# A change to a kernel

A Trainium2 kernel in raw Bass for eight cores. Each change is traced through the code before it is run; then its result is given, and at the end why.

## The inputs

From the reference program:

~~~python
D_MODEL = 1024
BATCH = 2
SEQ = 8192
DEPTH = 1
MLA_HEADS = 8
MLA_Q_LORA = 256
MLA_KV_LORA = 128
MLA_NOPE_DIM = 64
MLA_ROPE_DIM = 32
MLA_V_DIM = 64
FOX_HEADS = 8
FOX_HEAD_DIM = 64
D_FF = 4 * D_MODEL
Q_BLOCK = 128
ROPE_THETA = 10000.0
NORM_EPS = 1e-6
MAX_POS_OFFSET = 1024
FORGET_BIAS_LO = 1.0
FORGET_BIAS_HI = 6.0
IN_SPLITS = (MLA_Q_LORA, MLA_KV_LORA, MLA_ROPE_DIM,
             FOX_HEADS * FOX_HEAD_DIM, FOX_HEADS * FOX_HEAD_DIM, FOX_HEADS * FOX_HEAD_DIM,
             FOX_HEADS, D_MODEL, D_MODEL)
D_IN = sum(IN_SPLITS)
FORGET_COL_START = sum(IN_SPLITS[:6])
kernel_name = "hybrid_mla_fox_gated_block"
def setup_inputs(seed: int = 0) -> dict:
    key = jax.random.key(seed)
    ks = jax.random.split(key, 20)
    L = DEPTH
    def w(k, shape, fan_in):
        return jax.random.normal(k, shape, jnp.float32) * fan_in ** -0.5
    def gain(k, shape):
        return 1.0 + 0.05 * jax.random.normal(k, shape, jnp.float32)
    x = jax.random.normal(ks[0], (BATCH, SEQ, D_MODEL), jnp.float32)
    offset = jax.random.randint(ks[1], (BATCH, 1), 0, MAX_POS_OFFSET, dtype=jnp.int32)
    positions = (offset + jnp.arange(SEQ, dtype=jnp.int32)[None, :]).astype(jnp.int32)
    b_in = 0.02 * jax.random.normal(ks[2], (L, D_IN), jnp.float32)
    forget_bias = jnp.linspace(FORGET_BIAS_LO, FORGET_BIAS_HI, FOX_HEADS, dtype=jnp.float32)
    b_in = b_in.at[:, FORGET_COL_START:FORGET_COL_START + FOX_HEADS].add(forget_bias)
    return {
        "x": x,
        "positions": positions,
        "ln_pre_mix": gain(ks[3], (L, D_MODEL)),
        "ln_post_mix": gain(ks[4], (L, D_MODEL)),
        "ln_pre_mlp": gain(ks[5], (L, D_MODEL)),
        "ln_post_mlp": gain(ks[6], (L, D_MODEL)),
        "w_in": w(ks[7], (L, D_MODEL, D_IN), D_MODEL),
        "b_in": b_in,
        "q_a_norm": gain(ks[8], (L, MLA_Q_LORA)),
        "w_uq": w(ks[9], (L, MLA_Q_LORA, MLA_HEADS * (MLA_NOPE_DIM + MLA_ROPE_DIM)), MLA_Q_LORA),
        "kv_a_norm": gain(ks[10], (L, MLA_KV_LORA)),
        "w_uk": w(ks[11], (L, MLA_KV_LORA, MLA_HEADS * MLA_NOPE_DIM), MLA_KV_LORA),
        "w_uv": w(ks[12], (L, MLA_KV_LORA, MLA_HEADS * MLA_V_DIM), MLA_KV_LORA),
        "w_o_mla": w(ks[13], (L, MLA_HEADS * MLA_V_DIM, D_MODEL), MLA_HEADS * MLA_V_DIM),
        "w_o_fox": w(ks[14], (L, FOX_HEADS * FOX_HEAD_DIM, D_MODEL), FOX_HEADS * FOX_HEAD_DIM),
        "w_out": w(ks[15], (L, D_MODEL, D_MODEL), D_MODEL),
        "w_ff1": w(ks[16], (L, D_MODEL, D_FF), D_MODEL),
        "w_ff2": w(ks[17], (L, D_FF, D_MODEL), D_FF),
    }
~~~

## The kernel

This version passes the check below. Parts that the changes do not touch are left out, as marked.

~~~python
import contextlib
import types
import numpy as np
import ml_dtypes
import concourse.bass as bass
import concourse.mybir as mybir
from concourse.bass_utils import run_bass_kernel_spmd
F32 = mybir.dt.float32
BF16 = mybir.dt.bfloat16
I32 = mybir.dt.int32
AF = mybir.ActivationFunctionType
ALU = mybir.AluOpType
S = 8192
D = 1024
# ... lines 15 to 23 stand in the diff
    __slots__ = ("writers", "readers", "gen_deps")
    def __init__(self, after=()):
        self.writers = list(after)
        self.readers = []
        self.gen_deps = list(after)
def _snap(f):
# ... lines 30 to 32 left out
    for c in f.__closure__:
        try:
            cells.append(types.CellType(c.cell_contents))
        except ValueError:
# ... lines 37 to 58 stand in the diff
        self.dma = dma
        self.cost = 0.0
# ... lines 61 to 66 stand in the diff
        self.dsem = None
        self.dval = 0
        self.dprev = None
class Prog:
    ENGS = ("pe", "act", "dve", "pool", "sp")
    NRING = 12
# ... lines 73 to 76 left out
        self.seg = 0
    def _add(self, eng, fn, reads, writes, dma, cow=(), track=True, n=None):
        i = Ins(eng, _snap(fn), dma)
        i.idx = len(self.ins)
        i.cost = _cost(eng, dma, n)
        i.seg = self.seg
        i.nosig = not track
        deps = {}
# ... lines 85 to 87 left out
        for t in writes:
            g = list(t.writers) + list(t.readers)
            for w in g:
                deps[w.idx] = w
            t.gen_deps = g
# ... lines 93 to 98 stand in the diff
            t.writers = [i]
            t.readers = []
        for t in cow:
            t.writers.append(i)
        deps.pop(i.idx, None)
# ... lines 104 to 109 stand in the diff
        return i
    def op(self, eng, fn, reads=(), writes=(), cow=(), track=True, n=None):
        return self._add(eng, fn, reads, writes, False, cow, track, n)
    def dma(self, q, fn, reads=(), writes=(), cow=()):
        return self._add(q, fn, reads, writes, True, cow)
    def reschedule(self, segs):
# ... lines 116 to 119 left out
        for sg in sorted(by_seg):
            lst = by_seg[sg]
            if sg in segs:
                lst = self._list_schedule(lst)
            new.extend(lst)
        self.ins = new
# ... lines 126 to 204 stand in the diff
                lasts[i.eng] = i
        dmas = [i for i in order if i.dma]
# ... lines 207 to 211 left out
    def barrier(self):
        lasts = [v for v in self.last.values() if v is not None]
        dmas = list(self.dmas_since_barrier)
# ... lines 215 to 223 left out
    def emit(self, sems):
# ... lines 225 to 237 left out
        for i in self.ins:
            if i.dma:
# ... lines 240 to 242 left out
                i.dsem = sems["ring"][i.eng][slot]
# ... lines 244 to 249 left out
        def run_engine(engname, eng):
            waited = {}
            for i in per_eng[engname]:
# ... lines 253 to 256 left out
                for d in deps:
                    if d.dma:
                        s, v = d.dsem, d.dval
                    else:
                        if d.eng == engname and not i.dma and engname == "pe":
                            continue
                        s, v = sems["cnt"][d.eng], d.signo
# ... lines 264 to 266 left out
                for key, (s, v) in need.items():
                    if waited.get(key, 0) >= v:
                        continue
                    eng.wait_ge(s, v)
                    waited[key] = v
# ... lines 272 to 274 left out
                if i.dma:
                    r.then_inc(i.dsem, 16)
# ... lines 277 to 279 left out
class Ring:
    def __init__(self, n):
        self.n = n
        self.toks = [Tok() for _ in range(n)]
        self.i = -1
    def next(self):
        self.i += 1
        k = self.i % self.n
        return k, self.toks[k]
def build_program(dbg=False):
    nc = bass.Bass("TRN2", target_bir_lowering=False)
    P = Prog()
    def din(name, shape, dt=F32):
        return nc.dram_tensor(name, list(shape), dt, kind="ExternalInput")
    def dscr(name, shape, dt):
        return nc.dram_tensor(name, list(shape), dt, kind="Internal")
    xb_h = din("xb", [S, D])
    xo_h = din("xo", [NOWN, D])
    posb_h = din("posb", [128, 64], I32)
    poso_h = din("poso", [128, 16], I32)
    sel_h = din("selT", [128, 32], BF16)
    mask_h = din("maskT", [128, 64], BF16)
    ropec_h = din("ropec", [128, 64])
# ... lines 303 to 310 left out
    w_fk_h = din("w_fk", [4, 128, 1024])
    w_fv_h = din("w_fv", [128, 8 * 512])
    w_fq_h = din("w_fq", [4, 128, 1024])
    w_cq_h = din("w_cq", [128, 8 * 256])
    w_g_h = din("w_g", [2048, 1024])
    w_uq_h = din("w_uq", [128, 2 * 768])
    w_uk_h = din("w_uk", [128, 512])
    w_uv_h = din("w_uv", [128, 512])
    w_om_h = din("w_o_mla", [128, 4 * D])
    w_of_h = din("w_o_fox", [128, 4 * D])
    w_out_h = din("w_out", [128, 8 * D])
    w_ff1_h = din("w_ff1", [128, 8 * DFF])
    w_ff2_h = din("w_ff2", [128, 32 * D])
    out_h = nc.dram_tensor("out", [NOWN, D], F32, kind="ExternalOutput")
    KTf = dscr("KTf", [512, S], BF16).ap()
    KFX = dscr("KFX", [48, S], BF16)
# ... lines 327 to 331 left out
    QFX = dscr("QFX", [48, NOWN], BF16)
    QTm = dscr("QTm", [8, 96, NOWN], BF16).ap()
    SG = dscr("SG", [2, 8, 128, NOWN], BF16).ap()
    OT = dscr("OT", [2, 512, NOWN], F32).ap()
    DEN = dscr("DEN", [4, 16, 512], F32)
# ... lines 337 to 345 stand in the diff
    t_Kf, t_Kx, t_Km, t_KR, t_Vf, t_Vm, t_Qf, t_Qx, t_Qm, t_SG, t_OT, t_DEN = [tok4() for _ in range(12)]
    xb, xo = xb_h.ap(), xo_h.ap()
# ... lines 348 to 356 left out
    with contextlib.ExitStack() as es0:
        sb0 = mk_alloc(es0)
        sems = {"cnt": {}, "ring": {}}
        for e in Prog.ENGS:
            sems["cnt"][e] = es0.enter_context(nc.semaphore("c_" + e))
            sems["ring"][e] = [es0.enter_context(nc.semaphore(f"r_{e}{k}")) for k in range(Prog.NRING)]
        ident = sb0("ident", [128, 128], BF16)
# ... lines 364 to 371 stand in the diff
            gt = sbx(name, [128, len(idxs), D], F32)
            tk = Tok(after)
            for k, gi in enumerate(idxs):
# ... lines 375 to 382 left out
        P.op("dve", lambda e: e.memset(cst[:, 1:2], 1.0), [t_cst], [t_cst])
        def rstd_from_ss(ss_ap, n_feat, reads, rs_out, tok_out):
# ... lines 385 to 391 stand in the diff
                act_acc[0] += act_share[0]
                eng = "act" if act_acc[0] >= 1.0 else "dve"
# ... lines 394 to 402 left out
        def normA(x_ap, x_tok, g_ap, g_tok, xn_t, ring):
            st, st_tok = new_stat()
# ... lines 405 to 433 left out
        NKV = 3
        NQ = 3
        KT = sbX("KT", [96, NKV, 2048], BF16)
        VV = sbX("VV", [128, NKV, 1040], BF16)
        QQ = sbX("QQ", [96, NQ, 512], BF16)
        k_toks = [Tok() for _ in range(NKV)]
# ... lines 440 to 546 left out
        def x_steps(j):
            out = []
            for u in range(16):
                groups = slot_groups(j)
                for gi, grp in enumerate(groups):
                    cols = sum(b[2] for bank in grp for b in bank)
                    def step(u=u, grp=grp, gi=gi, n=len(groups)):
                        qk_exp(j, u, grp, gi == 0, gi == n - 1)
                        if len(infl) > LAG:
                            pv()
                    out.append((2 * cols / 2.4, step))
            return out
# ... lines 559 to 561 left out
        def merge(xs, ys, delay=0.0, end=0.97, after_y=None):
# ... lines 563 to 580 left out
        sbY = mk_alloc(esY)
        XS = 4
        xt = sbY("xt", [128, XS, D], F32)
        xt_ring = Ring(XS)
        xn = sbY("xn", [128, 3, D], BF16)
        xn_ring = Ring(3)
        hT = sbY("hT", [128, 2, 8, 512], BF16)
        hT_toks = [[Tok() for _ in range(4)] for _ in range(2)]
# ... lines 589 to 607 stand in the diff
            normB(xn, xk, xtok, hT[:, p % 2, :, t * 128:(t + 1) * 128], hT_toks[p % 2][t])
        def wtile(name, shape):
            return sbY(name, shape, BF16), Tok()
        def wload(dst, src, tk):
            P.dma("pool", lambda e: e.dma_start(out=dst, in_=src), [], [], [tk])
        wC, t_wC = wtile("wC", [128, 8, 168])
        wfk, _ = wtile("wfk", [128, 4, 8, 128])
        t_wfk = [Tok() for _ in range(4)]
        wfv, t_wfv = wtile("wfv", [128, 8, 512])
        wuk, t_wuk = wtile("wuk", [128, 512])
        wuv, t_wuv = wtile("wuv", [128, 512])
        wfq, _ = wtile("wfq", [128, 4, 8, 128])
# ... lines 620 to 639 stand in the diff
        g_kv = sbY("g_kv", [128, 1], F32)
# ... lines 641 to 650 left out
        for _, h_, off, C_ in col_specs:
            P.dma("sp", lambda e: e.dma_start(out=rowt[r_:r_ + C_, :], in_=bass.AP(h_, off, [[128, C_], [1, 128]])), [], [], [t_rowt])
            colv.append((r_, C_))
            r_ += C_
# ... lines 655 to 662 stand in the diff
        b_fk, b_fq, b_g, g_kv, g_q = [colb[:, a:a + n_] for a, n_ in colv]
# ... lines 664 to 668 left out
        P.op("pool", lambda e: e.affine_select(out=triU[:], in_=onesm[:], pattern=[[1, 128]], compare_op=ALU.is_ge,
# ... lines 670 to 681 stand in the diff
        vmst = sbY("vmst", [128, 8, 260], BF16)
# ... lines 683 to 707 left out
        kfst = sbY("kfst", [24, 2, 512], BF16)
# ... lines 709 to 743 stand in the diff
            ta = eg_ring.toks[0]
            a3 = ang.rearrange("p (n f) -> p n f", n=16)
            posb3 = bass.AP(posf, n0, [[80, 128], [1, 16], [0, 32]])
            invb3 = bass.AP(rc, 0, [[64, 128], [0, 16], [1, 32]])
            shb3 = bass.AP(rc, 32, [[64, 128], [0, 16], [1, 32]])
            P.op("dve", lambda e: e.tensor_tensor(out=a3, in0=posb3, in1=invb3, op=ALU.mult), [t_pos, t_posf], [ta])
            P.op("dve", lambda e: e.tensor_tensor(out=a3, in0=a3, in1=shb3, op=ALU.add), [ta], [ta])
            P.op("dve", lambda e: e.tensor_scalar(out=tq, in0=ang, scalar1=float(1.0 / (2 * PI)), scalar2=None, op0=ALU.mult), [ta], [ta])
            P.op("dve", lambda e: e.tensor_copy(out=ki, in_=tq), [ta], [t_qtmp])
            P.op("dve", lambda e: e.tensor_copy(out=tq, in_=ki), [t_qtmp], [ta])
            P.op("dve", lambda e: e.scalar_tensor_tensor(out=ang, in0=tq, scalar=float(-2 * PI), in1=ang, op0=ALU.mult, op1=ALU.add), [ta], [ta])
            P.op("dve", lambda e: e.tensor_scalar(out=ang, in0=ang, scalar1=-PI, scalar2=PI, op0=ALU.max, op1=ALU.min), [ta], [ta])
            P.op("act", lambda e: e.activation(out=dst, in_=a3, func=AF.Sin), [ta], [tok_dst])
# ... lines 757 to 763 left out
        def chunk_slots(p):
# ... lines 765 to 871 left out
            def uvproj(t):
                yp, _, ytk = ynext()
                P.op("pe", lambda e: e.matmul(yp, lhsT=ckvT[:, t * 128:(t + 1) * 128], rhs=wuv[:], start=True, stop=True), [t_ckvT, t_wuv], [ytk])
                dst = bass.AP(vmst, t * 65, [[8 * 260, 128], [260, 8], [1, 64]])
# ... lines 876 to 878 left out
            K_, V_, U_, C_ = 1.75, 1.75, 0.25, 0.65
            s0 = [(C_, lambda t=t: ckr_mm(t)) for t in range(4)] + [(0.0, ckn_norm), (0.0, f_log), (0.0, rope_k), (K_, lambda: kproj(0))]
            s1 = [(K_, lambda: kproj(1)), (K_, lambda: kproj(2)), (0.3, ckn_T), (K_, lambda: kproj(3)), (0.4, f_cum)]
# ... lines 882 to 896 stand in the diff
            cols = slice(k * 512, (k + 1) * 512)
            hTr = hT_toks[hs]
            def qfox(m):
                yp, _, ytk = ynext()
                for fc in range(8):
                    P.op("pe", lambda e: e.matmul(yp, lhsT=wfq[:, m, fc, :], rhs=hT[:, hs, fc, :], start=(fc == 0), stop=(fc == 7)), hTr + [t_wfq[m]], [ytk])
                sk, stok = kst_ring.next()
                evac_bias(kst[:, sk, :], yp, b_fq[:, m:m + 1], [ytk, t_colb], [stok])
                P.dma("sp", lambda e: e.dma_start(out=QTf[m * 128:(m + 1) * 128, cols], in_=kst[:, sk, :]), [stok], [], [t_Qf[k]])
            def cq_mm(t):
                yp, _, ytk = ynext()
                for fc in range(8):
                    P.op("pe", lambda e: e.matmul(yp[:, 0:256], lhsT=hT[:, hs, fc, t * 128:(t + 1) * 128], rhs=wcq[:, fc, :],
                                                  start=(fc == 0), stop=(fc == 7)), [hTr[t], t_wcq], [ytk], n=256)
                ck, ctok = cq_ring.next()
                P.op("dve", lambda e: e.tensor_tensor(out=cq[:, ck, :], in0=yp[:, 0:256], in1=b_cq[:], op=ALU.add), [ytk, t_bcq], [ctok], n=256)
                st, st_tok = new_stat()
                P.op("act", lambda e: e.activation(out=cqn[:, t, :], in_=cq[:, ck, :], func=AF.Square, accum_out=st[:, 0:1]), [ctok], [st_tok, cqn_toks[t]], n=256)
                rstd_from_ss(st[:, 0:1], 256, [st_tok], st[:, 2:4], st_tok)
                P.op("dve", lambda e: e.tensor_scalar(out=cqn[:, t, :], in0=cq[:, ck, :], scalar1=st[:, 2:3], scalar2=None, op0=ALU.mult),
                     [ctok, st_tok], [cqn_toks[t]], n=256)
            def cq_T(half):
                _, pb, ytk = ynext()
                for tt in range(2):
                    t = half * 2 + tt
                    for lc in range(2):
                        P.op("pe", lambda e: e.transpose(out=pb[:, (lc * 2 + tt) * 128:(lc * 2 + tt + 1) * 128], in_=cqn[:, t, lc * 128:(lc + 1) * 128], identity=ident[:]),
                             [cqn_toks[t], t_ident], [ytk], n=128)
                for lc in range(2):
                    fst = half == 0 and lc == 0
                    P.op("dve", lambda e: e.tensor_scalar(out=cqT[:, lc, half * 256:(half + 1) * 256], in0=pb[:, lc * 256:(lc + 1) * 256], scalar1=g_q[:, lc:lc + 1],
                                                         scalar2=None, op0=ALU.mult), [ytk, t_colb], ([t_cqT] if fst else []), ([] if fst else [t_cqT]), n=256)
            def qfull(t):
                n = 4 * k + t
                for hf in range(2):
                    yp, _, ytk = ynext()
                    for lc in range(2):
# ... lines 934 to 942 stand in the diff
                rr = [t_qf, t_cso]
                P.op("dve", lambda e: e.tensor_tensor(out=qtmp[:, 0], in0=x1, in1=co, op=ALU.mult), rr, [t_qtmp], n=128)
                P.op("dve", lambda e: e.tensor_tensor(out=qtmp[:, 1], in0=x2, in1=sn, op=ALU.mult), rr, [], [t_qtmp], n=128)
                P.op("dve", lambda e: e.tensor_tensor(out=qtmp[:, 2], in0=x2, in1=co, op=ALU.mult), rr, [], [t_qtmp], n=128)
                P.op("dve", lambda e: e.tensor_tensor(out=qtmp[:, 3], in0=x1, in1=sn, op=ALU.mult), rr, [], [t_qtmp], n=128)
                P.op("dve", lambda e: e.tensor_tensor(out=qb3[:, :, 64:80], in0=qtmp[:, 0], in1=qtmp[:, 1], op=ALU.subtract), [t_qtmp], [btok], n=128)
                P.op("dve", lambda e: e.tensor_tensor(out=qb3[:, :, 80:96], in0=qtmp[:, 2], in1=qtmp[:, 3], op=ALU.add), [t_qtmp], [], [btok], n=128)
                P.op("pool", lambda e: e.tensor_copy(out=qb3[:, :, 0:64], in_=q3[:, :, 0:64]), [t_qf], [], [btok])
# ... lines 951 to 958 stand in the diff
            eg_cur = [None]
# ... lines 960 to 971 stand in the diff
                P.op("dve", lambda e: e.tensor_scalar(out=eg[:, ek, hf * 512:(hf + 1) * 512], in0=yp, scalar1=b_g[:, gi:gi + 1], scalar2=-60.0, op0=ALU.add, op1=ALU.max),
                     [ytk, t_colb], ([etk] if hf == 0 else []), ([] if hf == 0 else [etk]))
                if hf:
                    P.op("act", lambda e: e.activation(out=eg[:, ek, :], in_=eg[:, ek, :], func=AF.Exp, scale=-1.0), [etk], [etk], n=1024)
                    P.op("act", lambda e: e.activation(out=eg[:, ek, :], in_=eg[:, ek, :], func=AF.Ln, bias=cst[:, 1:2]), [etk, t_cst], [etk], n=1024)
                    sk, stok = sgst_ring.next()
# ... lines 978 to 1010 stand in the diff
            for t in range(4):
                if p + 1 < 20:
                    out.append((0.0, lambda t=t: sA_normA(p + 1, t)))
# ... lines 1014 to 1029 stand in the diff
        for k in range(1, 4):
            act_share[0] = ACT_SHARE[k]
# ... lines 1032 to 1040 stand in the diff
                if not i.dma and not i.nosig and i.eng not in seen:
                    seen[i.eng] = i
# ... lines 1043 to 1053 left out
        def T2():
            return Tok(aft)
# ... lines 1056 to 1065 left out
        sb3 = mk_alloc(esP)
        wom = sb3("wom", [128, 4, D], BF16)
# ... lines 1068 to 1075 stand in the diff
        otu_ring = Ring2(2)
        rbc = sb3("rbc", [128, 2, 512], F32)
# ... lines 1078 to 1090 left out
        h2n = sb3("h2n", [128, 2, D], BF16)
        h2n_ring = Ring2(2)
        h2st = sb3("h2st", [128, 8, 512], BF16)
# ... lines 1094 to 1099 stand in the diff
            P.op("dve", lambda e: e.reciprocal(out=den[:, dk_, :], in_=den[:, dk_, :]), [dtok], [dtok], n=416)
            P.dma("sp", lambda e: e.dma_start(out=bass.AP(RDN, j * 8192, [[64, 128], [1, 64]]), in_=den[:, dk_, :]), [dtok], [t_RDN])
        def load_ot(j, mixer, kc):
            cols = slice(j * 512, (j + 1) * 512)
            uk, utok = otu_ring.next()
            bk, btok = rbc_ring.next()
# ... lines 1106 to 1159 left out
        def post_steps(j):
# ... lines 1161 to 1163 left out
            for t in range(4):
                out.append((3.7, lambda t=t: W(j, t)))
                if t:
                    out.append((0.6, lambda t=t: WB(j, t - 1)))
            out.append((0.6, lambda: WB(j, 3)))
# ... lines 1169 to 1186 stand in the diff
            st_()
# ... lines 1188 to 1191 left out
        with contextlib.ExitStack() as es3b:
            sb4 = mk_alloc(es3b)
# ... lines 1194 to 1197 left out
            h2T = sb4("h2T", [128, 8, 512], BF16)
            t_h2T = Tok()
            aT = sb4("aT", [128, 32, 512], BF16)
# ... lines 1201 to 1206 stand in the diff
            yo_ring = Ring(2)
            gbcC, t_gbcC = load_gains(sb4, "gbcC", [3])
# ... lines 1209 to 1282 left out
    rc = np.concatenate([invf, invf, np.zeros(16, np.float32), np.full(16, np.pi / 2, np.float32)])
# ... lines 1284 to 1319 left out
        idx = (128 * np.arange(64)[:, None] + 32 * g + np.arange(32)[None, :]).reshape(-1)
# ... lines 1321 to 1334 left out
        b, idx = own_idx[c]
# ... lines 1336 to 1339 left out
~~~

## The check

Each version is built for the chip and then run in the instruction-level simulator with its race detector on. The run must end, and the outputs must be finite and agree with the reference within bounds. A version can fail by a data race, a semaphore race, a deadlock, NaN or inf, wrong values, a read of memory that it has not written, or a refusal by the build. The simulator fills memory that was never written with NaN and refuses most reads of bytes that still belong to an earlier tile. The race detector takes semaphore waits and drains, with what follows from them, as order. Queue order serves between TensorE's matmuls and transposes, except in the row-tile case below; on another engine it does not order a compute instruction's write after an earlier compute instruction's read, whatever the distance. It also counts as data races, when nothing orders them, two engines on one PSUM bank and 32-partition quadrant, reads included; two matmuls from different row tiles of one tiling mode into one bank and quadrant; and two Pool instructions in which different Q7 cores both read or both write the same 16 partitions, the cores being counted from each operand's start partition. A wait on an engine's compute instruction covers its earlier compute instructions. Most reads of SBUF or PSUM bytes last written under another tensor's name are refused, padding included.

## Change 1, to the kernel above

~~~diff
--- before.py
+++ after.py
@@ -15,9 +15,9 @@
 NOWN = 2048
 DFF = 4096
 MASKV = -3.0e5
-RESCHED_SEGS = (0, 3, 4)
+RESCHED_SEGS = (0, 1)
 EPS = 1e-6
-ACT_SHARE = (0.5, 0.3, 0.2, 0.1)
+ACT_SHARE = (0.7, 0.4, 0.2, 0.1)
 PI = float(np.pi)
 C_CQ, C_CKV, C_KR, C_FQ, C_FK, C_FV, C_F, C_GA, C_GB = 0, 256, 384, 416, 928, 1440, 1952, 1960, 2984
 class Tok:
@@ -37,22 +37,29 @@
             cells.append(c)
     return types.FunctionType(f.__code__, f.__globals__, f.__name__, f.__defaults__, tuple(cells))
 _DEF_N = {"pe": 512, "act": 512, "dve": 512, "pool": 1024, "sp": 512}
+WINDOW = 700
+LAT = 170.0
+DMA_RATE = 230.0
+DMA_FIX = 1900.0
+class _Cap:
+    def dma_start(self, out=None, in_=None, **kw):
+        return max(out.nbytes(), in_.nbytes())
 def _cost(eng, dma, n):
     if dma:
-        return 600.0 if eng == "pool" else 60.0
+        return 560.0 if eng == "pool" else 320.0
     if n is None:
         n = _DEF_N[eng]
     if eng == "pe":
-        return max(n, 64) / 2.4 + 4.0
+        return max(n, 64) / 2.4 + 3.0
     if eng == "act":
-        return n / 1.2 + 170.0
+        return n / 1.2 + 100.0
     if eng == "dve":
-        return n / 0.96 + 100.0
+        return n / 0.96 + 90.0
     if eng == "pool":
-        return n / 0.9 + 150.0
+        return n / 0.46 + 150.0
     return 50.0
 class Ins:
-    __slots__ = ("eng", "fn", "idx", "deps", "sig", "signo", "dma", "dsem", "dval", "dprev", "cost", "seg", "bar", "nosig")
+    __slots__ = ("eng", "fn", "idx", "deps", "sig", "signo", "dma", "dsem", "dval", "dprev", "cost", "seg", "bar", "nosig", "nb")
     def __init__(self, eng, fn, dma):
         self.eng = eng
         self.fn = fn
@@ -61,6 +68,7 @@
         self.seg = 0
         self.bar = False
         self.nosig = False
+        self.nb = 0
         self.deps = []
         self.sig = False
         self.signo = 0
@@ -93,6 +101,8 @@
         for t in cow:
             for w in t.gen_deps:
                 deps[w.idx] = w
+            if eng == "pe" and t.writers and t.writers[-1].eng == "pe":
+                deps[t.writers[-1].idx] = t.writers[-1]
         for t in reads:
             t.readers.append(i)
         for t in writes:
@@ -104,6 +114,7 @@
         i.deps = list(deps.values())
         self.ins.append(i)
         if dma:
+            i.nb = i.fn(_Cap())
             self.dmas_since_barrier.append(i)
         elif track:
             self.last[eng] = i
@@ -126,79 +137,99 @@
         for k, i in enumerate(new):
             i.idx = k
     def _list_schedule(self, lst):
-        LAT = 150.0
-        DMA_LAT = 2500.0
         bars = [i for i in lst if i.bar]
         ops = [i for i in lst if not i.bar]
-        inseg = {id(i) for i in ops}
-        users = {id(i): [] for i in ops}
-        indeg = {}
-        for i in ops:
-            k = 0
+        pos = {id(i): k for k, i in enumerate(ops)}
+        users = [[] for _ in ops]
+        indeg = [0] * len(ops)
+        for k, i in enumerate(ops):
             for d in i.deps:
-                if id(d) in inseg:
-                    users[id(d)].append(i)
-                    k += 1
-            indeg[id(i)] = k
-        start, fin = {}, {}
-        depready = {}
+                p = pos.get(id(d))
+                if p is not None:
+                    users[p].append(k)
+                    indeg[k] += 1
+        fin = [0.0] * len(ops)
+        depready = [0.0] * len(ops)
+        done = [False] * len(ops)
         ready = {e: [] for e in self.ENGS}
-        for i in ops:
-            if indeg[id(i)] == 0:
-                depready[id(i)] = 0.0
-                ready[i.eng].append(i)
+        for k, i in enumerate(ops):
+            if indeg[k] == 0:
+                ready[i.eng].append(k)
         eng_free = {e: 0.0 for e in self.ENGS}
         dma_hist = {e: [] for e in self.ENGS}
+        pipe = 0.0
+        best = {}
+        stale = set(self.ENGS)
         order = []
+        lo = 0
+        lo_seen = -1
         remaining = len(ops)
         while remaining:
-            best = None
+            if lo != lo_seen:
+                for e in self.ENGS:
+                    if best.get(e) is None or ready[e] and len(ready[e]) > 0:
+                        stale.add(e)
+                lo_seen = lo
+            lim = lo + WINDOW
+            for e in stale:
+                cand = None
+                ef = eng_free[e]
+                h = dma_hist[e]
+                hl = h[len(h) - self.NRING] if len(h) >= self.NRING else 0.0
+                for k in ready[e]:
+                    if k >= lim:
+                        continue
+                    st = depready[k]
+                    if ops[k].dma and hl > st:
+                        st = hl
+                    if st < ef:
+                        st = ef
+                    if cand is None or (st, k) < cand:
+                        cand = (st, k)
+                best[e] = cand
+            stale = set()
+            pick = None
             for e in self.ENGS:
-                rl = ready[e]
-                if not rl:
-                    continue
-                ef = eng_free[e]
-                cand = None
-                for i in rl:
-                    st = depready[id(i)]
-                    if i.dma:
-                        h = dma_hist[e]
-                        if len(h) >= self.NRING:
-                            st = max(st, h[len(h) - self.NRING])
-                    st = max(st, ef)
-                    key = (st, i.idx)
-                    if cand is None or key < cand[0]:
-                        cand = (key, i)
-                if best is None or cand[0] < best[0]:
-                    best = cand
-            (st, _), i = best
-            ready[i.eng].remove(i)
-            start[id(i)] = st
+                c = best[e]
+                if c is not None and (pick is None or c < pick):
+                    pick = c
+            st, k = pick
+            i = ops[k]
+            e = i.eng
+            ready[e].remove(k)
+            stale.add(e)
             if i.dma:
-                eng_free[i.eng] = st + i.cost
-                f = st + i.cost + DMA_LAT
-                dma_hist[i.eng].append(f)
+                eng_free[e] = st + i.cost
+                pipe = max(pipe, st + i.cost) + i.nb / DMA_RATE
+                f = pipe + DMA_FIX
+                dma_hist[e].append(f)
             else:
                 f = st + i.cost
-                eng_free[i.eng] = f
-            fin[id(i)] = f
+                eng_free[e] = f
+            fin[k] = f
+            done[k] = True
+            while lo < len(ops) and done[lo]:
+                lo += 1
             order.append(i)
             remaining -= 1
-            for u in users[id(i)]:
-                indeg[id(u)] -= 1
-                if indeg[id(u)] == 0:
+            for u in users[k]:
+                indeg[u] -= 1
+                if indeg[u] == 0:
+                    w = ops[u]
                     dr = 0.0
-                    for d in u.deps:
-                        if id(d) in inseg:
-                            if d.eng == u.eng == "pe" and not u.dma:
-                                t = fin[id(d)]
-                            else:
-                                t = fin[id(d)] + LAT
+                    for d in w.deps:
+                        p = pos.get(id(d))
+                        if p is not None:
+                            t = fin[p]
+                            if not (ops[p].eng == "pe" and w.eng == "pe"):
+                                t += LAT
                             if t > dr:
                                 dr = t
-                    depready[id(u)] = dr
-                    ready[u.eng].append(u)
-        self.sim_end = max(fin.values()) if fin else 0.0
+                    depready[u] = dr
+                    ready[w.eng].append(u)
+                    stale.add(w.eng)
+        self.sim_end = max(fin) if fin else 0.0
+        self.sim_fin = {id(i): fin[k] for k, i in enumerate(ops)}
         lasts = {}
         for i in order:
             if not i.dma and not i.nosig:
@@ -337,9 +368,8 @@
     RDN = dscr("RDN", [4, 16, 512], F32)
     X1 = dscr("X1", [NOWN, D], F32).ap()
     H2T = dscr("H2T", [4, 128, 8 * 512], BF16).ap()
-    WGb = dscr("WGb", [2048, 1024], BF16).ap()
     FF2b = dscr("FF2b", [128, 32 * D], BF16).ap()
-    t_WGb, t_FF2b = Tok(), Tok()
+    t_FF2b = Tok()
     t_X1, t_H2T, t_out, t_RDN = [Tok() for _ in range(4)]
     def tok4():
         return [Tok() for _ in range(4)]
@@ -364,8 +394,6 @@
         identf = sb0("identf", [128, 128], F32)
         cst = sb0("cst", [128, 4], F32)
         stat = sb0("stat", [128, 64], F32)
-        junk = sb0("junk", [128, D], BF16)
-        t_junk = [Tok(), Tok()]
         t_ident, t_identf, t_cst = [Tok() for _ in range(3)]
         gain_hs = [g_pre_mix_h, g_post_mix_h, g_pre_mlp_h, g_post_mlp_h]
         def load_gains(sbx, name, idxs, after=()):
@@ -385,7 +413,7 @@
             P.op("act", lambda e: e.activation(out=rs_out[:, 1:2], in_=ss_ap, func=AF.Ln, scale=1.0 / n_feat, bias=cst[:, 0:1]),
                  reads + [t_cst], [tok_out], n=1)
             P.op("act", lambda e: e.activation(out=rs_out[:, 0:1], in_=rs_out[:, 1:2], func=AF.Exp, scale=-0.5), [tok_out], [tok_out], n=1)
-        act_share = [0.5]
+        act_share = [ACT_SHARE[0]]
         act_acc = [0.0]
         def evac_copy(out_ap, in_ap, reads, writes, eng=None, cow=(), n=512):
             if eng is None:
@@ -589,19 +617,16 @@
         gbcA, t_gbcA = load_gains(sbY, "gbcA", [0])
         seq = []
         for k in range(4):
-            seq += [4 * k, 4 * k + 1, 4 * k + 2, 16 + k, 4 * k + 3]
+            seq += [4 * k, 4 * k + 1, 4 * k + 2, 4 * k + 3, 16 + k]
         tilesA, normed = {}, {}
-        def sA_load(p):
+        def sA_load(p, t):
             ci = seq[p]
             src, r0 = (xb, ci * 512) if ci < 16 else (xo, (ci - 16) * 512)
-            lst = []
-            for t in range(4):
-                k, tk = xt_ring.next()
-                P.dma("sp", lambda e: e.dma_start(out=xt[:, k, :], in_=src[r0 + t * 128:r0 + (t + 1) * 128, :]), [], [tk])
-                lst.append((k, tk))
-            tilesA[p] = lst
+            k, tk = xt_ring.next()
+            P.dma("sp", lambda e: e.dma_start(out=xt[:, k, :], in_=src[r0 + t * 128:r0 + (t + 1) * 128, :]), [], [tk])
+            tilesA[(p, t)] = (k, tk)
         def sA_normA(p, t):
-            k, tk = tilesA[p][t]
+            k, tk = tilesA[(p, t)]
             normed[(p, t)] = normA(xt[:, k, :], tk, gbcA[:, 0, :], t_gbcA, xn, xn_ring)
         def sA_normB(p, t):
             xk, xtok = normed[(p, t)]
@@ -620,20 +645,16 @@
         t_wfq = [Tok() for _ in range(4)]
         wcq, t_wcq = wtile("wcq", [128, 8, 256])
         wuq, t_wuq = wtile("wuq", [128, 2, 768])
-        NWG = 4
-        wG, _ = wtile("wG", [128, NWG, 1024])
-        wG_ring = Ring(NWG)
-        sA_load(0)
+        wG, _ = wtile("wG", [128, 16, 1024])
+        t_wG = [Tok() for _ in range(16)]
+        for t in range(4):
+            sA_load(0, t)
         wload(wC[:].rearrange("p a b -> p (a b)"), w_c_h.ap(), t_wC)
-        for m in range(4):
-            wload(wfk[:, m].rearrange("p a b -> p (a b)"), w_fk_h.ap()[m], t_wfk[m])
-        wload(wfv[:].rearrange("p a b -> p (a b)"), w_fv_h.ap(), t_wfv)
-        wload(wuk[:], w_uk_h.ap(), t_wuk)
-        wload(wuv[:], w_uv_h.ap(), t_wuv)
-        wload(wcq[:].rearrange("p a b -> p (a b)"), w_cq_h.ap(), t_wcq)
-        for m in range(4):
-            wload(wfq[:, m].rearrange("p a b -> p (a b)"), w_fq_h.ap()[m], t_wfq[m])
-        wload(wuq[:].rearrange("p a b -> p (a b)"), w_uq_h.ap(), t_wuq)
+        pref = [lambda: wload(wcq[:].rearrange("p a b -> p (a b)"), w_cq_h.ap(), t_wcq)]
+        pref += [lambda m=m: wload(wfq[:, m].rearrange("p a b -> p (a b)"), w_fq_h.ap()[m], t_wfq[m]) for m in range(4)]
+        pref += [lambda: wload(wuq[:].rearrange("p a b -> p (a b)"), w_uq_h.ap(), t_wuq)]
+        def wg_load(gi):
+            wload(wG[:, gi, :], w_g_h.ap()[gi * 128:(gi + 1) * 128, :], t_wG[gi])
         b_fk = sbY("b_fk", [128, 4], F32)
         b_fq = sbY("b_fq", [128, 4], F32)
         b_g = sbY("b_g", [128, 16], F32)
@@ -655,8 +676,24 @@
         nrow = r_
         P.dma("sp", lambda e: e.dma_start(out=b_ckr[:, 0:160], in_=bcast_rows(b_in_h, C_CKV, 160)), [], [], [t_bckr])
         P.dma("sp", lambda e: e.dma_start(out=b_ckr[:, 160:168], in_=bcast_rows(b_in_h, C_F, 8)), [], [], [t_bckr])
+        for m in range(4):
+            wload(wfk[:, m].rearrange("p a b -> p (a b)"), w_fk_h.ap()[m], t_wfk[m])
+        wload(wfv[:].rearrange("p a b -> p (a b)"), w_fv_h.ap(), t_wfv)
+        wload(wuk[:], w_uk_h.ap(), t_wuk)
+        wload(wuv[:], w_uv_h.ap(), t_wuv)
         P.dma("sp", lambda e: e.dma_start(out=b_fv[:], in_=bcast_rows(b_in_h, C_FV, 512)), [], [], [t_bfv])
         P.dma("sp", lambda e: e.dma_start(out=b_cq[:], in_=bcast_rows(b_in_h, C_CQ, 256)), [], [], [t_bcq])
+        csb = sbY("csb", [128, 64, 32], F32)
+        cso = sbY("cso", [128, 16, 32], F32)
+        posi = sbY("posi", [128, 80], I32)
+        posf = sbY("posf", [128, 80], F32)
+        rc = sbY("rc", [128, 64], F32)
+        t_pos, t_posf, t_cso = Tok(), Tok(), Tok()
+        t_csb = [Tok() for _ in range(4)]
+        P.dma("sp", lambda e: e.dma_start(out=posi[:, 0:64], in_=posb_h.ap()), [], [], [t_pos])
+        P.dma("sp", lambda e: e.dma_start(out=posi[:, 64:80], in_=poso_h.ap()), [], [], [t_pos])
+        P.dma("sp", lambda e: e.dma_start(out=rc[:], in_=ropec_h.ap()), [], [], [t_pos])
+        P.op("dve", lambda e: e.tensor_copy(out=posf[:], in_=posi[:]), [t_pos], [t_posf], n=80)
         yp, _, ytk = ynext()
         P.op("pe", lambda e: e.matmul(yp[:, 0:nrow], lhsT=rowt[0:nrow, :], rhs=identf[0:nrow, 0:nrow], start=True, stop=True), [t_rowt, t_identf], [ytk], n=64)
         P.op("dve", lambda e: e.tensor_copy(out=colb[:, 0:nrow], in_=yp[:, 0:nrow]), [ytk], [t_colb], n=32)
@@ -670,12 +707,7 @@
                                               fill=0.0, base=0, channel_multiplier=-1), [t_onesm], [t_tri])
         P.op("dve", lambda e: e.tensor_copy(out=IE[:, 0:128], in_=identf[:]), [t_identf], [], [t_IE], n=128)
         P.dma("sp", lambda e: e.dma_start(out=IE[:, 128:160], in_=sel_h.ap()), [], [], [t_IE])
-        P.op("pool", lambda e: e.memset(KT[0:24, 0, :], 1.0), [], [k_toks[0]])
-        for q in range(4):
-            P.dma("sp", lambda e: e.dma_start(out=KFX.ap()[24:48, q * 2048:(q + 1) * 2048], in_=KT[0:24, 0, :]), [k_toks[0]], [], [t_Kx[q]])
-        for q in range(4):
-            P.dma("sp", lambda e: e.dma_start(out=QFX.ap()[0:24, q * 512:(q + 1) * 512], in_=KT[0:24, 0, 0:512]), [k_toks[0]], [], [t_Qx[q]])
-        NKST = 8
+        NKST = 6
         kst = sbY("kst", [128, NKST, 512], BF16)
         kst_ring = Ring(NKST)
         vst = sbY("vst", [128, 8, 260], BF16)
@@ -709,35 +741,25 @@
         kfst_ring = Ring(2)
         qfst = sbY("qfst", [24, 2, 512], BF16)
         qfst_toks = [Tok(), Tok()]
-        csb = sbY("csb", [128, 64, 32], F32)
-        cso = sbY("cso", [128, 16, 32], F32)
-        posi = sbY("posi", [128, 80], I32)
-        posf = sbY("posf", [128, 80], F32)
-        rc = sbY("rc", [128, 64], F32)
-        t_pos, t_posf, t_cso = Tok(), Tok(), Tok()
-        t_csb = [Tok() for _ in range(4)]
         cq = sbY("cq", [128, 2, 256], F32)
+        NEG = 1
         cq_ring = Ring(2)
         cqn = sbY("cqn", [128, 4, 256], BF16)
         cqn_toks = [Tok() for _ in range(4)]
         cqT = sbY("cqT", [128, 2, 512], BF16)
         t_cqT = Tok()
-        qf = sbY("qf", [128, 768], F32)
-        t_qf = Tok()
         qtmp = sbY("qtmp", [128, 4, 8, 16], F32)
         t_qtmp = Tok()
-        qb = sbY("qb", [128, 4, 768], BF16)
-        qb_toks = [Tok() for _ in range(4)]
-        qmst = sbY("qmst", [96, 2, 8, 128], BF16)
-        qmst_ring = Ring(2)
-        eg = sbY("eg", [128, 2, 1024], F32)
-        eg_ring = Ring(2)
+        qb = sbY("qb", [128, 2, 768], BF16)
+        qb_toks = [Tok() for _ in range(2)]
+        qmst = sbY("qmst", [96, 1, 8, 128], BF16)
+        qmst_ring = Ring(1)
+        eg = sbY("eg", [128, NEG, 1024], F32)
+        eg_ring = Ring(NEG)
+        qf = eg[:, 0, 0:768]
+        t_qf = eg_ring.toks[0]
         sgst = sbY("sgst", [128, 2, 1024], BF16)
         sgst_ring = Ring(2)
-        P.dma("sp", lambda e: e.dma_start(out=posi[:, 0:64], in_=posb_h.ap()), [], [], [t_pos])
-        P.dma("sp", lambda e: e.dma_start(out=posi[:, 64:80], in_=poso_h.ap()), [], [], [t_pos])
-        P.dma("sp", lambda e: e.dma_start(out=rc[:], in_=ropec_h.ap()), [], [], [t_pos])
-        P.op("dve", lambda e: e.tensor_copy(out=posf[:], in_=posi[:]), [t_pos], [t_posf], n=80)
         def rope_piece(dst, tok_dst, n0):
             ang, tq = eg[:, 0, 0:512], eg[:, 0, 512:1024]
             ki = qtmp[:].rearrange("p a b c -> p (a b c)").bitcast(I32)
@@ -882,15 +904,6 @@
             s2 = [(V_, lambda: vproj(0)), (U_, lambda: ukproj(0)), (U_, lambda: ukproj(1)), (V_, lambda: vproj(1)), (0.3, krot_T), (U_, lambda: ukproj(2)), (U_, lambda: ukproj(3))]
             s3 = [(V_, lambda: vproj(2)), (0.6, f_T), (U_, lambda: uvproj(0)), (U_, lambda: uvproj(1)), (V_, lambda: vproj(3)), (U_, lambda: uvproj(2)), (U_, lambda: uvproj(3))]
             return [s0, s1, s2, s3]
-        wg_held = {}
-        def wg_load(k, gi):
-            gk, gtk = wG_ring.next()
-            if k == 0:
-                P.dma("pool", lambda e: e.dma_start(out=wG[:, gk, :], in_=w_g_h.ap()[gi * 128:(gi + 1) * 128, :]), [], [gtk])
-                P.dma("sp", lambda e: e.dma_start(out=WGb[gi * 128:(gi + 1) * 128, :], in_=wG[:, gk, :]), [gtk], [], [t_WGb])
-            else:
-                P.dma("sp", lambda e: e.dma_start(out=wG[:, gk, :], in_=WGb[gi * 128:(gi + 1) * 128, :]), [t_WGb], [gtk])
-            wg_held[(k, gi)] = (gk, gtk)
         def q_slots(p):
             k = seq[p] - 16
             hs = p % 2
@@ -934,9 +947,9 @@
                         P.op("pe", lambda e: e.matmul(yp[:, 0:384], lhsT=cqT[:, lc, t * 128:(t + 1) * 128], rhs=wuq[:, lc, hf * 384:(hf + 1) * 384],
                                                       start=(lc == 0), stop=(lc == 1)), [t_cqT, t_wuq], [ytk], n=384)
                     evac_copy(qf[:, hf * 384:(hf + 1) * 384], yp[:, 0:384], [ytk], ([t_qf] if hf == 0 else []), cow=([] if hf == 0 else [t_qf]), n=384)
-                btok = qb_toks[t]
-                q3 = qf[:].rearrange("p (h d) -> p h d", h=8)
-                qb3 = qb[:, t, :].rearrange("p (h d) -> p h d", h=8)
+                btok = qb_toks[t % 2]
+                q3 = qf.rearrange("p (h d) -> p h d", h=8)
+                qb3 = qb[:, t % 2, :].rearrange("p (h d) -> p h d", h=8)
                 x1, x2 = q3[:, :, 64:80], q3[:, :, 80:96]
                 sn = bass.AP(cso, n * 32, [[16 * 32, 128], [0, 8], [1, 16]])
                 co = bass.AP(cso, n * 32 + 16, [[16 * 32, 128], [0, 8], [1, 16]])
@@ -951,8 +964,8 @@
             def q_T(t):
                 _, pb, ytk = ynext()
                 for h in range(8):
-                    P.op("pe", lambda e: e.transpose(out=pb[0:96, h * 128:(h + 1) * 128], in_=qb[:, t, h * 96:(h + 1) * 96], identity=ident[:]),
-                         [qb_toks[t], t_ident], [ytk], n=128)
+                    P.op("pe", lambda e: e.transpose(out=pb[0:96, h * 128:(h + 1) * 128], in_=qb[:, t % 2, h * 96:(h + 1) * 96], identity=ident[:]),
+                         [qb_toks[t % 2], t_ident], [ytk], n=128)
                 mk, mtk = qmst_ring.next()
                 evac_copy(qmst[:, mk], pb[0:96, :].rearrange("p (h t) -> p h t", h=8), [ytk], [mtk], n=1024)
                 P.dma("sp", lambda e: e.dma_start(out=QTm[:, :, k * 512 + t * 128:k * 512 + (t + 1) * 128].rearrange("h r c -> r h c"), in_=qmst[:, mk]), [mtk], [], [t_Qm[k]])
@@ -960,12 +973,9 @@
             def gate(gi):
                 mixer, oc = gi // 8, gi % 8
                 hf = gi % 2
-                gk, gtk = wg_held[(k, gi)]
                 yp, _, ytk = ynext()
                 for fc in range(8):
-                    P.op("pe", lambda e: e.matmul(yp, lhsT=wG[:, gk, fc * 128:(fc + 1) * 128], rhs=hT[:, hs, fc, :], start=(fc == 0), stop=(fc == 7)), hTr + [gtk], [ytk])
-                if gi + NWG < 16:
-                    wg_load(k, gi + NWG)
+                    P.op("pe", lambda e: e.matmul(yp, lhsT=wG[:, gi, fc * 128:(fc + 1) * 128], rhs=hT[:, hs, fc, :], start=(fc == 0), stop=(fc == 7)), hTr + [t_wG[gi]], [ytk])
                 if hf == 0:
                     eg_cur[0] = eg_ring.next()
                 ek, etk = eg_cur[0]
@@ -978,33 +988,59 @@
                     P.op("act", lambda e: e.activation(out=sgst[:, sk, :], in_=eg[:, ek, :], func=AF.Exp, scale=-1.0), [etk], [stok], n=1024)
                     P.dma("sp", lambda e: e.dma_start(out=SG[mixer, oc - 1:oc + 1, :, cols].rearrange("c p x -> p c x"),
                                                       in_=sgst[:, sk, :].rearrange("p (c x) -> p c x", c=2)), [stok], [], [t_SG[k]])
-            def wg_first():
-                for gi in range(NWG):
-                    wg_load(k, gi)
             G_ = 1.75
-            s0 = [(0.0, wg_first)] + [(0.95, lambda t=t: cq_mm(t)) for t in range(4)] + [(G_, lambda m=m: qfox(m)) for m in range(4)]
-            s1 = [(0.3, lambda: cq_T(0)), (0.3, lambda: cq_T(1))] + [(G_, lambda g=g: gate(g)) for g in range(0, 2)] + \
-                 [(0.7, lambda: qfull(0))] + [(G_, lambda g=g: gate(g)) for g in range(2, 4)]
-            s2 = []
-            for t in range(1, 4):
-                s2 += [(0.7, lambda t=t: qfull(t)), (G_, lambda g=2 + 2 * t: gate(g)), (G_, lambda g=3 + 2 * t: gate(g)), (0.5, lambda t=t - 1: q_T(t))]
-            s3 = [(G_, lambda g=g: gate(g)) for g in range(10, 12)] + [(0.5, lambda: q_T(3))] + [(G_, lambda g=g: gate(g)) for g in range(12, 16)]
+            s0 = [(0.95, lambda t=t: cq_mm(t)) for t in range(4)] + [(G_, lambda m=m: qfox(m)) for m in range(4)] + \
+                 [(0.3, lambda: cq_T(0)), (0.3, lambda: cq_T(1))]
+            for t in range(4):
+                s0.append((0.7, lambda t=t: qfull(t)))
+                if t:
+                    s0.append((0.5, lambda t=t: q_T(t - 1)))
+            s0.append((0.5, lambda: q_T(3)))
+            s1, s2, s3 = [[(G_, lambda g=g: gate(g)) for g in range(*r)] for r in ((0, 5), (5, 10), (10, 16))]
             return [s0, s1, s2, s3]
         for t in range(4):
             sA_normA(0, t)
             sA_normB(0, t)
-        sA_load(1)
+        for t in range(4):
+            sA_load(1, t)
         rope_piece(csb[:, 0:16, :], t_csb[0], 0)
-        rope_piece(cso[:], t_cso, 64)
-        for q in range(1, 4):
-            rope_piece(csb[:, 16 * q:16 * q + 16, :], t_csb[q], 16 * q)
-        ff2_pref = list(range(8))
-        def emit_ff2(n=1):
+        MAGIC = 12582912.0
+        def rope_pool(dst, tok_dst, n0):
+            kq = eg[:, 0, 0:512].rearrange("p (n f) -> p n f", n=16)
+            ta = eg_ring.toks[0]
+            posb3 = bass.AP(posf, n0, [[80, 128], [1, 16], [0, 32]])
+            invb3 = bass.AP(rc, 0, [[64, 128], [0, 16], [1, 32]])
+            shb3 = bass.AP(rc, 32, [[64, 128], [0, 16], [1, 32]])
+            P.op("pool", lambda e: e.tensor_tensor(out=dst, in0=posb3, in1=invb3, op=ALU.mult), [t_pos, t_posf], [tok_dst], n=512)
+            P.op("pool", lambda e: e.tensor_tensor(out=dst, in0=dst, in1=shb3, op=ALU.add), [tok_dst], [tok_dst], n=512)
+            P.op("pool", lambda e: e.tensor_scalar(out=kq, in0=dst, scalar1=float(1.0 / (2 * PI)), scalar2=MAGIC, op0=ALU.mult, op1=ALU.add), [tok_dst], [ta], n=512)
+            P.op("pool", lambda e: e.tensor_scalar(out=kq, in0=kq, scalar1=-MAGIC, scalar2=float(-2 * PI), op0=ALU.add, op1=ALU.mult), [ta], [ta], n=512)
+            P.op("pool", lambda e: e.tensor_tensor(out=dst, in0=dst, in1=kq, op=ALU.add), [ta, tok_dst], [tok_dst], n=512)
+            P.op("pool", lambda e: e.tensor_scalar(out=dst, in0=dst, scalar1=-PI, scalar2=PI, op0=ALU.max, op1=ALU.min), [tok_dst], [tok_dst], n=512)
+        def rope_rest(k):
+            if k < 3:
+                rope_pool(csb[:, 16 * k + 16:16 * k + 32, :], t_csb[k + 1], 16 * k + 16)
+            elif k == 3:
+                rope_pool(cso[:], t_cso, 64)
+            else:
+                P.op("act", lambda e: e.activation(out=csb[:, 16:64, :], in_=csb[:, 16:64, :], func=AF.Sin), t_csb[1:4], t_csb[1:4], n=1536)
+                P.op("act", lambda e: e.activation(out=cso[:], in_=cso[:], func=AF.Sin), [t_cso], [t_cso], n=512)
+        pref += [lambda g=g: wg_load(g) for g in range(16)]
+        def ff2_cast(i_):
+            P.dma("pool", lambda e: e.dma_start(out=FF2b[i_ * 4:(i_ + 1) * 4, :].rearrange("p (k d) -> (p k) d", d=D),
+                                                in_=w_ff2_h.ap()[i_ * 4:(i_ + 1) * 4, :].rearrange("p (k d) -> (p k) d", d=D)), [], [], [t_FF2b])
+        pref2 = [lambda i=i: ff2_cast(i) for i in range(32)]
+        def emit_pref(lst, n):
             for _ in range(n):
-                if ff2_pref:
-                    i_ = ff2_pref.pop(0)
-                    P.dma("pool", lambda e: e.dma_start(out=FF2b[i_ * 16:(i_ + 1) * 16, :].rearrange("p (k d) -> (p k) d", d=D),
-                                                        in_=w_ff2_h.ap()[i_ * 16:(i_ + 1) * 16, :].rearrange("p (k d) -> (p k) d", d=D)), [], [], [t_FF2b])
+                if lst:
+                    lst.pop(0)()
+        def ones_rows():
+            P.op("pool", lambda e: e.memset(KT[0:24, 0, :], 1.0), [], [k_toks[0]])
+            for q in range(4):
+                P.dma("sp", lambda e: e.dma_start(out=KFX.ap()[24:48, q * 2048:(q + 1) * 2048], in_=KT[0:24, 0, :]), [k_toks[0]], [], [t_Kx[q]])
+            for q in range(4):
+                P.dma("sp", lambda e: e.dma_start(out=QFX.ap()[0:24, q * 512:(q + 1) * 512], in_=KT[0:24, 0, 0:512]), [k_toks[0]], [], [t_Qx[q]])
+        pref.insert(0, ones_rows)
         def y_steps(p):
             slots = chunk_slots(p) if seq[p] < 16 else q_slots(p)
             out = []
@@ -1014,16 +1050,27 @@
                 out += slots[t]
                 if p + 1 < 20:
                     out.append((0.5, lambda t=t: sA_normB(p + 1, t)))
-            if p + 2 < 20:
-                out.append((0.0, lambda: sA_load(p + 2)))
-            if p >= 6:
-                out.append((0.0, emit_ff2))
+                if p + 2 < 20:
+                    out.append((0.0, lambda t=t: sA_load(p + 2, t)))
+                if p == 1:
+                    out.append((0.0, lambda t=t: rope_rest(t)))
+                if p == 2 and t == 0:
+                    out.append((0.0, lambda: rope_rest(4)))
+                if p < 6:
+                    out.append((0.0, lambda: emit_pref(pref, 1 if p < 2 else 2)))
+                elif p >= 10:
+                    out.append((0.0, lambda: emit_pref(pref2, 1)))
             return out
-        def tile_steps(k):
-            return [s_ for p in range(5 * k, 5 * k + 5) for s_ in y_steps(p)]
-        for _, st_ in tile_steps(0):
+        yl = []
+        marks = []
+        for p in range(20):
+            st_ = y_steps(p)
+            if seq[p] >= 16:
+                n0 = next(i for i, s_ in enumerate(st_) if s_[0] == 1.75 and i > 16)
+                marks.append(len(yl) + n0)
+            yl += st_
+        for _, st_ in yl[:marks[0]]:
             st_()
-        P.seg += 1
         yb["list"] = y_own
         n_of = [16 * (j + 1) for j in range(4)]
         first_of = [sum(n_of[:j]) for j in range(5)]
@@ -1032,9 +1079,9 @@
             piece_lim[0] = first_of[k]
             def open_next():
                 piece_lim[0] = first_of[k + 1]
-            merge(x_steps(k - 1), tile_steps(k), after_y=open_next)
+            merge(x_steps(k - 1), yl[marks[k - 1]:(marks[k] if k < 3 else len(yl))], after_y=open_next)
         act_share[0] = 0.0
-        emit_ff2(100)
+        emit_pref(pref2, 100)
         def soft_after():
             seen = {}
             for i in reversed(P.ins):
@@ -1068,8 +1115,10 @@
         wof = sb3("wof", [128, 4, D], BF16)
         wout = sb3("wout", [128, 8, D], BF16)
         t_wom, t_wof, t_wout = T2(), T2(), T2()
-        for wt_, wh_, tk_ in ((wom, w_om_h, t_wom), (wof, w_of_h, t_wof), (wout, w_out_h, t_wout)):
-            P.dma("pool", lambda e: e.dma_start(out=wt_[:].rearrange("p a b -> p (a b)"), in_=wh_.ap()), [], [], [tk_])
+        wo_steps = []
+        for wt_, wh_, tk_, nk in ((wom, w_om_h, t_wom, 4), (wof, w_of_h, t_wof, 4), (wout, w_out_h, t_wout, 8)):
+            for kc in range(nk):
+                wo_steps.append((1.0, lambda wt_=wt_, wh_=wh_, tk_=tk_, kc=kc: P.dma("pool", lambda e: e.dma_start(out=wt_[:, kc, :], in_=wh_.ap()[:, kc * D:(kc + 1) * D]), [], [], [tk_])))
         otm = sb3("otm", [128, 2, 4, 512], BF16)
         otm_tok = T2()
         otu = sb3("otu", [128, 2, 512], F32)
@@ -1094,6 +1143,8 @@
         h2st_toks = [T2() for _ in range(4)]
         gbcB, t_gbcB = load_gains(sb3, "gbcB", [1, 2], aft)
         sg_loaded = {}
+        junk = sb3("junk", [128, D], BF16)
+        t_junk = [T2()]
         def load_den(j):
             dk_, dtok = den_ring.next()
             P.dma("sp", lambda e: e.dma_start(out=den[:, dk_, :], in_=bass.AP(DEN, j * 8192, [[64, 128], [1, 64]])), [t_DEN[j]], [dtok])
@@ -1169,18 +1220,16 @@
             return out
         def ff1_load(kc):
             P.dma("pool", lambda e: e.dma_start(out=wff1[:, kc, :], in_=w_ff1_h.ap()[:, kc * DFF:(kc + 1) * DFF]), [], [], [t_wff1])
-        ps = []
+        ps = [(14.0, lambda: None)] + [(3.0, s_) for _, s_ in wo_steps]
         for j in range(3):
             ps_j = post_steps(j)
             for kc in range(3):
                 if 3 * j + kc < 8:
                     ps_j.insert(11 + 4 * kc, (0.0, lambda n=3 * j + kc: ff1_load(n)))
             ps += ps_j
-        P.seg += 1
         piece_lim[0] = len(pieces)
-        merge(x_steps(3), ps, delay=0.05, end=0.96)
+        merge(x_steps(3), ps, end=0.96)
         x_flush()
-        P.seg += 1
         yb["list"] = y_all
         act_share[0] = 0.5
         for _, st_ in post_steps(3):
@@ -1201,6 +1250,8 @@
             aT_toks = [Tok() for _ in range(32)]
             rl = sb4("rl", [128, 2, 512], BF16)
             rl_ring = Ring(2)
+            junk = sb4("junk2", [128, D], BF16)
+            t_junk = [Tok(), Tok()]
             x1l = sb4("x1l", [128, 2, D], F32)
             x1l_ring = Ring(2)
             yo = sb4("yo", [128, 2, D], F32)
~~~

### Trace

1. The diff in order, without judgement.
- Constants: rescheduled segments become (0,1); `ACT_SHARE` changes; a new cost model has `WINDOW = 700`; `_Cap` reads DMA sizes; `Ins.nb` is added.
- `_add`: a PE `cow` writer gains a dependency on the previous PE writer.
- `_list_schedule` is rewritten.
- `WGb` goes; `junk` moves out of `sb0`.
- `seq` puts 16+k after 4k+3; `sA_load` works per tile.
- `wG` holds 16 slots with 16 tokens; weight loads are deferred in `pref`; the position loads move up.
- `kst` goes 8 to 6, `qb` 4 to 2, `qmst` 2 to 1, `eg` 2 to 1; `qf` aliases `eg`.
- Three of the four later rope pieces plus the own one run on Pool, with Sin on ACT.
- q steps all sit in s0, gates in s1 to s3; `marks` cut the Y list; FF2 casts come in 32 pieces.
- Three `P.seg += 1` go; `wom`, `wof` and `wout` load in 16 pieces; `junk` appears in `sb3` and `sb4`.

2. Can the new scheduler stall or break order? An op enters `ready` only when `indeg` is 0, and deps point to lower positions, so the op at `lo` always has its deps done and satisfies `k < lim`. When `lo` moves, engines with ready work become stale and are recomputed. Hence `pick` is never None. Every recorded dep precedes its user, on PE as well, where `emit` skips the wait and relies on TensorE order. The emitted ring code still takes slots in final order.

3. The attention code is now reordered. Could accumulating matmuls swap? Ops with `writes` chain through `t.writers`. Ops with `cow` formerly depended only on `gen_deps`; the added line `deps[t.writers[-1].idx] = t.writers[-1]` chains consecutive PE ones. The order of `first_mm` and accumulating matmuls under one token is kept. The attention body is left out, so nothing more is claimed.

4. `_Cap` calls `out.nbytes()` on access patterns when each DMA is added. Visible calls use keywords `out=` and `in_=`. The existence of `nbytes` is not printed; it remains a builder unknown.

5. x tiles. `xt_ring` has 4 slots. Load (0,t) takes slot t, and load (1,t) retakes slot t after `sA_normA(0,t)`. In trip p the order per t is normA(p+1,t), slots, normB(p+1,t), load(p+2,t). Slot t holds (p+1,t), already read by normA; `[tk]` in writes waits for it. At p=17, load(19,t) is the last; p=18 normalises it.

6. Deferred weights. `pref` holds ones_rows, wcq, 4 wfq, wuq and 16 wG: 23 entries. p=0 and p=1 pop 4 each (8 in all), p=2 pops 8 (16), p=3 finishes. The first q tile is p=4, so all writers are recorded before the reads. `ones_rows` memsets KT slot 0 under `k_toks[0]`, and its DMAs are readers of that token, so a later K load waits. It runs at p=0, before any attention.

7. `wG[:, gi, :]` is read under `t_wG[gi]` and written once. No reuse remains, so dropping the ring drops no needed wait.

8. Does `qf` on `eg` clash? `t_qf = eg_ring.toks[0]`, and with `NEG = 1` every gate uses that same token. `qfull` half 0 writes it, half 1 is `cow` after the same generation, and the DVE and Pool readers register on it. The next gate's first `tensor_scalar` has `[etk]` in writes and waits for those readers. In the Y list a gate pair split across slots (4 in s1, 5 in s2) has only norm, load and prefetch steps between; none touches `eg` at p≥4. `eg_cur` persists inside `q_slots`.

9. `qb` with two slots: the sequence is qfull(0), qfull(1), q_T(0), qfull(2), q_T(1), qfull(3), q_T(2), q_T(3). Slot 0 is rewritten by qfull(2) after q_T(0) was recorded as reader. `qmst` with one slot waits on its store DMA through `mtk`.

10. Rope. Piece 0 serves tiles 0 to 15, chunks 0 to 3. Chunk 4 is at p=5; pieces 1 to 3 and `cso` are computed at p=1 and their Sin at p=2. `cso` is first read at p=4. Operands are SBUF fp32 of 16×32, all from partition 0, so each Q7 core keeps its own partitions, and the Pool chain has a token on each link, which `emit` turns into waits. Adding and subtracting 12582912 rounds to an integer in fp32: position 9215 gives about 1467 turns, well inside range. The clamp then bounds the Sin input.

11. `marks`. For p=4, s0 has 4+4+2+4+3+1 = 18 steps at indices 1 to 18 after normA. qfox entries with 1.75 are at 5 to 8, excluded by `i > 16`; then normB, load, prefetch and normA precede the first gate. For p=19, s0 ends at 17 and a gate follows the pref2 step, so `next` finds one. At `marks[0]`, K/V chunks 0 to 3 and Q block 0 are recorded, which is what `x_steps(0)` needs. At `marks[k]` the same holds for block k, before `open_next`. The last slice runs to the end of `yl`.

12. FF2: 32 pieces of 4 rows make 128. Slots from p=10 number 40, and `emit_pref(pref2, 100)` empties any remainder. Output projections: 4, 4 and 8 slices, each `cow` on a `T2()` token whose `gen_deps` is `aft`, recorded ahead of every post step.

13. The riskiest place: `soft_after` takes the last tracked instruction per engine in program order, yet this region is now rescheduled as segment 0. Could a Y instruction land after that "last" one and still touch memory reused by `sb3`? The last Y work is gates 0 to 15 of p=19. With one `eg`, each gate pair's DVE writes wait for the previous pair's final Exp, so the gates' DVE and ACT work is chained by data, and matmuls follow through their banks. normA, q_T and qfull work is sixteen gates earlier, and the pick `(st, k)` favours the lower index on ties. No inversion is found, though it rests on timing for those older ops. How `aft` treats DMAs is left out.

14. `junk`: `_snap` copies cells at record time, so post steps get the `sb3` buffer. Its users are left out, including whether any indexes `t_junk[1]` or runs before `sb3`.

15. Space. `wG` grows by 12×2048 = 24576 bytes. Cuts are junk 2048, kst 2048, qf 3072, qb 3072, qmst 2048 and eg 4096: 16384. Net +8192 bytes per partition during Y; the total cannot be formed. In the post phase `junk` merely moves.

16. Weighing: no certain fault follows from the printed lines. The riskiest new access is the `wom` load over Y memory under `aft`, held by the single-`eg` chain and its tokens. Residual risks are that ordering, then space and the unseen `junk` uses. A pass is forecast.

Verdict before the run: it passes the check (chance of passing: 71 in 100).

### Result

The version passed the check. It also gave the right result on a Trainium2 chip.

## Why change 1 passed

A near version failed with a data race:

~~~text
RaceCondition: Single-core race (core 0)
READ(wG) without proper synchronization with prior op WRITE(wG) that updates r_pool2 to 48, but this READ only waited on r_pool2 >= 32. The prior op is SDMA packets on SWDGE queue 0 (qPoolDynamic) engines 0,1,2,3,4,5,6,7,8,9,10,11,12,13,14,15 (#26 on engine 0).
Prior Instruction I-26757 :  PL DMACopy out=[dt.bfloat16@wG_set+12288:[[16384, 128], [1, 1024]]] in=[dt.float32@w_g_set+1572864:[[1024, 128], [1, 1024]]] queue=qPoolDynamic mode=Copy oob_is_err=True cce_op=AluOpType.bypass single_packet=False ant_dge_precooked=False  update:S[r_pool2]+=16
[cut]
~~~

From that version to this one:

~~~diff
--- before.py
+++ after.py
@@ -1058,5 +1058,5 @@
                     out.append((0.0, lambda: rope_rest(4)))
                 if p < 6:
-                    out.append((0.0, lambda: emit_pref(pref, 1)))
+                    out.append((0.0, lambda: emit_pref(pref, 1 if p < 2 else 2)))
                 elif p >= 10:
                     out.append((0.0, lambda: emit_pref(pref2, 1)))
~~~

The easiest break is the deferred loading of `wG`. `pref` holds 23 entries: `ones_rows`, one `wcq`, four `wfq`, one `wuq` and sixteen `wg_load`. The line `emit_pref(pref, 1 if p < 2 else 2)` pops 4, 4 and 8 over p=0, 1, 2, and the last 7 in p=3. The first gates come at p=4, so every `t_wG[gi]` has its writer when a matmul registers as reader.

The near version pops one per t. After p=3 it has popped 16, so `wG` slots 0 to 8 are loaded. At p=4 it records 9, 10 and 11 before s3, and s3 then records gates 10 to 15. Gates 12 to 15 are recorded before their loads. Such a read gets no dependency on its load. The load passes its token as `cow`, which takes only `gen_deps` and no readers, so the rescheduler may hoist it.

The message fits: output offset 12288 is 12 × 1024 and source offset 1572864 is 12 × 128 × 1024, the load of gi 12. The read waited for 32 where that load brings `r_pool2` to 48. The reader is likely gate 12 at p=4. The deciding rule comes from the code: a read gets a dependency on a writer only if the writer is recorded first. The Trainium skill's rule is that DMA data has landed only at the full increment.

The trace in hindsight. The forecast was right. Step 6 decided it: 23 entries, 8 popped by p=1, 16 by p=2, the rest in p=3, before p=4 reads. It did not say that a `cow` load ignores earlier readers, the reason why a late load races.

False: step 1, "Three of the four later rope pieces plus the own one"; there are three later `csb` pieces, all on Pool, plus `cso`. Step 10, "position 9215"; the largest is 1023 + 8191 = 9214.

Step 13 rested partly on a timing guess and on the left-out treatment of DMAs; steps 14 and 15 on left-out `junk` users and an unformable total. The result settles the space and `nbytes` doubts; for the `aft` order it shows only that this schedule ran clean.

To carry over. When weight loads are deferred into a queue popped between steps, count the pops before the first consumer is recorded: a tracker that builds dependencies in record order gives an earlier-recorded read no wait on a later-recorded load.
